# A change to a kernel

A Trainium2 kernel in raw Bass for eight cores. Each change is traced through the code before it is run; then its result is given, and at the end why.

## The inputs

From the reference program:

~~~python
D_MODEL = 1024
BATCH = 2
SEQ = 8192
DEPTH = 1
GRID_W = 64
HEAD_DIM = 64
A_Q_HEADS = 8
A_KV_HEADS = 2
A_GROUP = A_Q_HEADS // A_KV_HEADS
A_WIDTH = A_Q_HEADS * HEAD_DIM
B_HEADS = 4
B_V_DIM = 2 * HEAD_DIM
B_WIDTH = B_HEADS * B_V_DIM
ROPE_THETA = 10000.0
AXIAL_THETA = 10000.0
Q_BLOCK = 128
NORM_EPS = 1e-6
D_FF = -(-8 * D_MODEL // (3 * 256)) * 256
SPLIT_SIZES = (
    A_Q_HEADS * HEAD_DIM,
    A_KV_HEADS * HEAD_DIM,
    A_KV_HEADS * HEAD_DIM,
    B_HEADS * 2 * HEAD_DIM,
    B_HEADS * 2 * HEAD_DIM,
    B_HEADS * B_V_DIM,
    D_MODEL,
    D_MODEL,
)
IN_WIDTH = sum(SPLIT_SIZES)
def setup_inputs(seed: int = 0) -> dict:
    key = jax.random.key(seed)
    ks = jax.random.split(key, 20)
    def nrm(k, shape, scale):
        return jax.random.normal(k, shape, jnp.float32) * scale
    def gain(k, shape):
        return 1.0 + 0.02 * jax.random.normal(k, shape, jnp.float32)
    return {
        "x": nrm(ks[0], (BATCH, SEQ, D_MODEL), 1.0),
        "norm_mix": gain(ks[1], (DEPTH, D_MODEL)),
        "w_in": nrm(ks[2], (DEPTH, D_MODEL, IN_WIDTH), D_MODEL ** -0.5),
        "q_norm_a": gain(ks[3], (DEPTH, HEAD_DIM)),
        "k_norm_a": gain(ks[4], (DEPTH, HEAD_DIM)),
        "lambda_q1": nrm(ks[5], (DEPTH, HEAD_DIM), 0.1),
        "lambda_k1": nrm(ks[6], (DEPTH, HEAD_DIM), 0.1),
        "lambda_q2": nrm(ks[7], (DEPTH, HEAD_DIM), 0.1),
        "lambda_k2": nrm(ks[8], (DEPTH, HEAD_DIM), 0.1),
        "subln_b": gain(ks[9], (DEPTH, B_V_DIM)),
        "w_proj_a": nrm(ks[10], (DEPTH, A_WIDTH, D_MODEL), A_WIDTH ** -0.5),
        "w_proj_b": nrm(ks[11], (DEPTH, B_WIDTH, D_MODEL), B_WIDTH ** -0.5),
        "w_out": nrm(ks[12], (DEPTH, D_MODEL, D_MODEL), D_MODEL ** -0.5),
        "norm_ffn": gain(ks[13], (DEPTH, D_MODEL)),
        "w_gate_ffn": nrm(ks[14], (DEPTH, D_MODEL, D_FF), D_MODEL ** -0.5),
        "w_up_ffn": nrm(ks[15], (DEPTH, D_MODEL, D_FF), D_MODEL ** -0.5),
        "w_down_ffn": nrm(ks[16], (DEPTH, D_FF, D_MODEL), D_FF ** -0.5),
        "norm_final": gain(ks[17], (D_MODEL,)),
    }
~~~

## The kernel

This version passes the check below. Parts that the changes do not touch are left out, as marked.

~~~python
import math
from collections import namedtuple
from contextlib import ExitStack
import numpy as np
import concourse.bass as bass
import concourse.mybir as mybir
from concourse.bass_utils import run_bass_kernel_spmd
F32 = mybir.dt.float32
BF16 = mybir.dt.bfloat16
AF = mybir.ActivationFunctionType
ALU = mybir.AluOpType
AX = mybir.AxisListType
S = 8192
D = 1024
# ... lines 15 to 18 left out
NVEC = 3 * 1024 + 2 * 64 + 256
SBUF_FIRST = 16512
SBUF_END = 229368
NT = S // 128
NQ = NOWN // 128
# ... lines 24 to 27 left out
def bc_mid(ap2d, h):
    (ps, pn), (s, n) = ap2d.ap
    return bass.AP(ap2d.tensor, ap2d.offset, [[ps, pn], [0, h], [s, n]])
def bc_last(ap2d, n):
    (ps, pn), (s, h) = ap2d.ap
    return bass.AP(ap2d.tensor, ap2d.offset, [[ps, pn], [s, h], [0, n]])
def bc_heads(ap3d, h):
    (ps, pn), (s0, n0), (s1, n1) = ap3d.ap
    return bass.AP(ap3d.tensor, ap3d.offset, [[ps, pn], [s0, n0], [0, h], [s1, n1]])
def heads(ap, h):
    return ap.rearrange("p (h d) -> p h d", h=h)
def wview(w, p=128):
    return w.ap().rearrange("(c p) n -> p c n", p=p)
# ... lines 41 to 53 left out
def Sems(nc, es, prefix, names):
    return namedtuple("Sems", names)(*[es.enter_context(nc.semaphore(prefix + n)) for n in names.split()])
def build_program():
    nc = bass.Bass("TRN2", target_bir_lowering=False)
    def din(name, shape, dt=F32):
        return nc.dram_tensor(name, shape, dt, kind="ExternalInput")
    x_all = din("x_all", [S, D])
    tab_all = din("tab_all", [S, 256])
    w_kv = din("w_kv", [D, 1280])
    w_q = din("w_q", [D, 1024])
    w_g = din("w_g", [D, 2048])
# ... lines 65 to 70 left out
    vecs = din("vecs", [1, NVEC])
    subln_col = din("subln_col", [128, 1])
    ident_in = din("ident", [128, 128])
    out = nc.dram_tensor("out", [NOWN, D], F32, kind="ExternalOutput")
    kT_scr = nc.dram_tensor("kT_scr", [128, 5 * S], BF16, kind="Internal")
    vA_scr = nc.dram_tensor("vA_scr", [128, 64 * 130], BF16, kind="Internal")
    vB_scr = nc.dram_tensor("vB_scr", [128, 64 * 512], BF16, kind="Internal")
    g_scr = nc.dram_tensor("g_scr", [NOWN, 2048], BF16, kind="Internal")
    r_scr = nc.dram_tensor("r_scr", [16, 1024], F32, kind="Internal")
    x2_scr = nc.dram_tensor("x2_scr", [NOWN, D], F32, kind="Internal")
    with ExitStack() as es:
        es.enter_context(nc.allow_low_precision("bf16 matmul operands, fp32 accumulation"))
        PS = [es.enter_context(nc.psum_tensor(f"ps{i}", [128, 1024], F32)) for i in range(4)]
        m = SbufMap(nc, SBUF_FIRST)
        vec_b = m.put("vec_b", [128, NVEC], F32)
        ident_f = m.put("ident_f", [128, 128], F32)
        ident = m.put("ident_b", [128, 128], BF16)
# ... lines 88 to 90 left out
        cst = m.put("cst", [128, 16], F32)
        lam_w = m.put("lam_w", [128, 128], F32)
        U1 = m.put("U1", [128, 8, NOWN], BF16)
        U2 = m.put("U2", [128, 12 * NOWN], BF16)
        stage_off = m.off
        gmix_b = vec_b[:, 0:1024]
        gffn_b = vec_b[:, 1024:2048]
        gfin_b = vec_b[:, 2048:3072]
        gq_b = vec_b[:, 3072:3136]
        gk_b = vec_b[:, 3136:3200]
        neglam_col = cst[:, 4:5]
        gcol = cst[:, 5:6]
        eps_col = eps_t[:, 0:1]
        qT_all = U1
        h2T = U1
        oaT = U2[0:64, 0:8 * NOWN].rearrange("p (h n) -> p h n", h=8)
        obT = U2[:, 8 * NOWN:12 * NOWN].rearrange("p (h n) -> p h n", h=4)
        aT = U2[:, 0:22 * 1024].rearrange("p (k n) -> p k n", k=22)
# ... lines 109 to 129 stand in the diff
            dve.tensor_scalar(out=cst[:, 4:5], in0=cst[:, 4:5], scalar1=-LAMBDA_INIT, scalar2=None, op0=ALU.add)
            dve.tensor_scalar(out=cst[:, 5:6], in0=cst[:, 5:6], scalar1=1.0 - LAMBDA_INIT, scalar2=None, op0=ALU.mult).then_inc(c.dve, 1)
        def const_act(act):
            act.wait_ge(c.dve, 2)
            act.activation(out=cst[:, 2:4], in_=cst[:, 0:2], func=AF.Exp).then_inc(c.act, 1)
        NG = NT // 4
        m = SbufMap(nc, stage_off)
        k_xt = m.many(5, "xt", [128, D], F32)
        k_junk = m.put("xjunk", [128, D], BF16)
        k_xg = m.many(3, "xg", [128, D], BF16)
        k_xT = m.many(3, "xT", [128, 8, 128], BF16)
        assert m.off - stage_off >= 16384 + 16640
        k_tab = m.many(3, "tab", [128, 4, 256], F32)
        k_t1 = m.put("t1", [128, 512], F32)
        k_t2 = m.put("t2", [128, 512], F32)
        zA_off = m.off
        k_zA = m.many(2, "zA", [128, 4, 128], F32)
        k_kg = m.put("kg", [128, 4, 128], F32)
# ... lines 148 to 154 left out
        k_rs = m.put("xrs", [128, 64], F32)
        k_postB = m.many(4, "kpostB", [128, 512], BF16)
        postA_off = m.off
        k_postA = m.many(2, "kpostA", [128, 4, 128], BF16)
        vstA = m.many(2, "vstA", [128, 4, 130], BF16)
        Wg = m.put("Wg", [128, 8, 2048], BF16)
        xT_own = U2[:, 0:16384].rearrange("p (t c n) -> p t c n", t=16, c=8)
        Wq = U2[:, 16384:24576].rearrange("p (c n) -> p c n", c=8)
        U1f = U1[:].rearrange("p c n -> p (c n)")
        Wkv = U1f[:, 0:10240].rearrange("p (c n) -> p c n", c=8)
        kst = [U1f[:, 10240:12800].rearrange("p (b n) -> p b n", b=5), U1f[:, 12800:15360].rearrange("p (b n) -> p b n", b=5)]
        vstB = m.many(2, "vstB", [128, 4, 512], BF16)
        kv_end = m.off
        kx = [es.enter_context(nc.semaphore(f"k_xin{i}")) for i in range(5)]
        kt = [es.enter_context(nc.semaphore(f"k_tab{i}")) for i in range(3)]
        kko = [es.enter_context(nc.semaphore(f"k_kout{i}")) for i in range(2)]
        kvo = [es.enter_context(nc.semaphore(f"k_vout{i}")) for i in range(2)]
        k = Sems(nc, es, "k_", "w wq wg ones ssq lnx rsx xg xT xTe z vB zA vA kg sqA hsum hln hrs t2 postB u2 usum postA kT kTe gx")
        KT_SEQ = []
        for it in range(NT + 8):
            if it % 2 == 1 and 0 <= (it - 3) // 2 < NT // 2 and it >= 3:
                KT_SEQ.append((it, "B", (it - 3) // 2))
            if it % 4 == 0 and it >= 8 and (it - 8) // 4 < NG:
                KT_SEQ.append((it, "A", (it - 8) // 4))
        def kt_place(kind, n):
            return [x[1:] for x in KT_SEQ].index((kind, n))
# ... lines 181 to 188 stand in the diff
                    pool.wait_ge(kx[t % 5], 16 * (t // 5 + 1))
# ... lines 190 to 201 stand in the diff
                    pool.tensor_tensor(out=heads(k_kg[:].rearrange("p t c -> p (t c)"), 8), in0=heads(k_zA[g % 2][:].rearrange("p t c -> p (t c)"), 8),
                                       in1=bc_mid(gk_b, 8), op=ALU.mult).then_inc(k.kg, 1)
        def kv_load_tab(sp, g):
            if g >= 3:
                if g - 3 < NG:
                    sp.wait_ge(k.postB, 4 * (g - 2))
                    sp.wait_ge(k.u2, g - 2)
                else:
                    sp.wait_ge(q.postB, 4 * (g - 3 - NG + 1))
                    sp.wait_ge(q.tabx, g - 3 - NG + 1)
            r0 = (g % NG) * 512
            sp.dma_start(out=k_tab[g % 3][:], in_=tab_all.ap()[r0:r0 + 512, :].rearrange("(t p) c -> p t c", p=128)).then_inc(kt[g % 3], 16)
        def kv_store_kT(sp, g):
            sp.wait_ge(k.kTe, 1 + max(kt_place("A", g), kt_place("B", 2 * g + 1)))
            sp.dma_start(out=kT_scr.ap().rearrange("p (b n) -> p b n", b=5)[:, :, g * 512:(g + 1) * 512], in_=kst[g % 2]).then_inc(kko[g % 2], 16)
        def kv_sp(sp):
            for it in range(NT + 12):
                t = it
                if t < NT:
                    if t >= 5:
                        sp.wait_ge(k.xg, t - 4)
# ... lines 223 to 229 stand in the diff
                if it >= 12 and it % 4 == 0 and it // 4 - 3 < NG:
                    g = it // 4 - 3
                    sp.wait_ge(k.vA, 4 * (g + 1))
                    sp.dma_start(out=vA_scr.ap()[:, g * 520:(g + 1) * 520], in_=vstA[g % 2][:].rearrange("p t c -> p (t c)")).then_inc(kvo[g % 2], 16)
                    sp.wait_ge(k.vB, 4 * (g + 1))
                    sp.dma_start(out=vB_scr.ap()[:, g * 2048:(g + 1) * 2048], in_=vstB[g % 2][:].rearrange("p t c -> p (t c)")).then_inc(kvo[g % 2], 16)
                    if g < NG - 1:
                        kv_store_kT(sp, g)
        def kv_z(t):
            zs = t % 2
            return PS[2 * zs][:, 0:512], PS[2 * zs][:, 512:1024], PS[2 * zs + 1][:, 0:256]
        def kv_pe_T(pe, t):
            pe.wait_ge(k.xg, t + 1)
            if t >= 1:
                pe.wait_ge(k.xTe, t)
            for cc in range(8):
                ins = pe.transpose(pT_ap[:, cc * 128:(cc + 1) * 128], k_xg[t % 3][:, cc * 128:(cc + 1) * 128], ident[:])
            ins.then_inc(k.xT, 1)
        def kv_pe_kT(pe, e):
            _, kind, n = KT_SEQ[e]
            if kind == "B":
                pe.wait_ge(k.postB, 2 * n + 2)
            else:
                pe.wait_ge(k.postA, n + 1)
            if e >= 1:
                pe.wait_ge(k.kTe, e)
            if kind == "B":
                for b in range(4):
                    for j in range(2):
                        o = (2 * b + j) * 128
                        ins = pe.transpose(pKT_ap[:, o:o + 128], k_postB[(2 * n + j) % 4][:, b * 128:(b + 1) * 128], ident[:])
            else:
                for j in range(4):
# ... lines 263 to 271 stand in the diff
                    kv_pe_T(pe, t + 1)
                if t < NT:
                    zvB, zkB, zA = kv_z(t)
                    xT = kv_xT(t)
                    pe.wait_ge(k.xTe, t + 1)
                    if t >= 2:
                        pe.wait_ge(k.vB, t - 1)
                        pe.wait_ge(k.vA, t - 1)
                        pe.wait_ge(k.t2, t - 1)
                    for cc in range(8):
                        pe.matmul(zvB, lhsT=xT[:, cc, :], rhs=Wkv[:, cc, 0:512], start=(cc == 0), stop=(cc == 7))
                        pe.matmul(zkB, lhsT=xT[:, cc, :], rhs=Wkv[:, cc, 512:1024], start=(cc == 0), stop=(cc == 7))
                        ins = pe.matmul(zA, lhsT=xT[:, cc, :], rhs=Wkv[:, cc, 1024:1280], start=(cc == 0), stop=(cc == 7))
                    ins.then_inc(k.z, 1)
                if t >= NT:
                    continue
                for e in range(len(KT_SEQ)):
                    if KT_SEQ[e][0] == it:
                        kv_pe_kT(pe, e)
        def kv_pe_rest(pe, it):
            for e in range(len(KT_SEQ)):
                if KT_SEQ[e][0] == it:
                    kv_pe_kT(pe, e)
        def kv_act_xT(act, t):
# ... lines 296 to 298 left out
            act.activation(out=kv_xT(t)[:].rearrange("p c n -> p (c n)") if t >= NQ else kv_xT(t).rearrange("p c n -> p (c n)"),
                           in_=pT_ap, func=AF.Copy).then_inc(k.xTe, 1)
        def kv_act_ssq(act, t):
# ... lines 302 to 305 left out
            if t % 4 == 3:
# ... lines 307 to 311 left out
                act.activation(out=k_ln[:], in_=k_ss[:, four], func=AF.Ln, scale=1.0 / D, bias=eps_col).then_inc(k.lnx, 1)
                act.wait_ge(k.lnx, g + 1)
                act.activation(out=k_rs[:, four], in_=k_ln[:], func=AF.Exp, scale=-0.5).then_inc(k.rsx, 1)
        def kv_act_kT(act, e):
            _, kind, n = KT_SEQ[e]
            g = n // 2 if kind == "B" else n
            act.wait_ge(k.kT, e + 1)
            if g >= 2 and not (kind == "B" and n % 2 == 1):
                act.wait_ge(kko[g % 2], 16 * (g // 2))
            if kind == "B":
                c0 = (n % 2) * 256
                act.activation(out=kst[g % 2][:, 1:5, c0:c0 + 256], in_=pKT_ap.rearrange("p (b n) -> p b n", b=4), func=AF.Copy).then_inc(k.kTe, 1)
            else:
                act.activation(out=kst[g % 2][:, 0, :], in_=pKT_ap[:, 0:512], func=AF.Copy).then_inc(k.kTe, 1)
        def kv_act_norm(act, g):
            act.wait_ge(k.zA, 4 * (g + 1))
            if g >= 1:
                act.wait_ge(k.hsum, g)
            act.activation(out=k_sqA[:], in_=k_zA[g % 2][:].rearrange("p t c -> p (t c)"), func=AF.Square).then_inc(k.sqA, 1)
        def kv_act_hrs(act, g):
            act.wait_ge(k.hsum, g + 1)
            if g >= 1:
                act.wait_ge(k.hrs, g)
            act.activation(out=k_hs[:, 8:16], in_=k_hs[:, 0:8], func=AF.Ln, scale=1.0 / 64, bias=eps_col).then_inc(k.hln, 1)
            act.wait_ge(k.hln, g + 1)
            if g >= 1:
# ... lines 338 to 344 stand in the diff
            for it in range(NT + 8):
                if it + 1 < NT:
                    kv_act_xT(act, it + 1)
                t = it - 1
                if 0 <= t < NT:
                    g = t // 4
                    act.wait_ge(k.z, t + 1)
                    if t % 4 == 0 and g >= 2:
                        act.wait_ge(kvo[g % 2], 32 * (g // 2))
                    act.activation(out=vstB[g % 2][:, t % 4, :], in_=kv_z(t)[0], func=AF.Copy, scale=k_rs[:, t:t + 1]).then_inc(k.vB, 1)
                if it >= 5 and it % 4 == 1 and (it - 5) // 4 < NG:
                    kv_act_norm(act, (it - 5) // 4)
                for e in range(len(KT_SEQ)):
                    if KT_SEQ[e][0] == it - 1 and it - 1 < NT:
                        kv_act_kT(act, e)
                if it >= 6 and it % 4 == 2 and (it - 6) // 4 < NG:
# ... lines 361 to 372 stand in the diff
                    rs = k_rs[:, t:t + 1]
                    tab = k_tab[g % 3]
                    dve.wait_ge(k.z, t + 1)
                    dve.wait_ge(k.rsx, g + 1)
                    if j == 0 and g >= 2:
                        dve.wait_ge(kvo[g % 2], 32 * (g // 2))
                        dve.wait_ge(k.kg, g - 1)
                        dve.wait_ge(k.sqA, g - 1)
                    dve.tensor_scalar(out=k_zA[g % 2][:, j, :], in0=zA[:, 0:128], scalar1=rs, scalar2=None, op0=ALU.mult).then_inc(k.zA, 1)
                    dve.tensor_scalar(out=heads(vstA[g % 2][:, j, :], 2)[:, :, 0:64], in0=heads(zA[:, 128:256], 2), scalar1=rs, scalar2=None,
                                      op0=ALU.mult).then_inc(k.vA, 1)
                    if j == 0:
                        dve.wait_ge(kt[g % 3], 16 * (g // 3 + 1))
                    if t >= 1:
                        dve.wait_ge(k.postB, t)
                    z3, t13, t23 = heads(zkB, 8), heads(k_t1[:], 8), heads(k_t2[:], 8)
                    tc, ts = tab[:, j, 128:192], tab[:, j, 192:256]
# ... lines 390 to 394 left out
                    if t >= 4:
                        dve.wait_ge(k.kT, kt_place("B", (t - 4) // 2) + 1)
                    dve.tensor_tensor(out=k_postB[t % 4][:], in0=k_t1[:], in1=k_t2[:], op=ALU.add).then_inc(k.postB, 1)
                if it >= 5 and it % 4 == 1 and (it - 5) // 4 < NG:
# ... lines 399 to 418 left out
                if it >= 6 and it % 4 == 2 and (it - 6) // 4 < NG:
                    g = (it - 6) // 4
                    dve.wait_ge(k.usum, g + 1)
                    dve.wait_ge(k.hrs, g + 1)
                    if g >= 2:
                        dve.wait_ge(k.kT, kt_place("A", g - 2) + 1)
                    dve.tensor_tensor(out=heads(k_postA[g % 2][:].rearrange("p t c -> p (t c)"), 8), in0=heads(k_u1[:], 8),
                                      in1=bc_last(k_hs[:, 16:24], 64), op=ALU.mult).then_inc(k.postA, 1)
        q_uq = SbufMap(nc, zA_off).put("uq", [128, 4, 512], F32)
        q_tabx = SbufMap(nc, u2_off).put("tabx", [128, 4, 128], F32)
        q_postA = SbufMap(nc, postA_off).put("qpostA", [128, 4, 512], BF16)
        m = SbufMap(nc, kv_end)
        q_hs = m.put("q_hs", [128, 96], F32)
        q_postB = k_postB
        q_sq = k_sqA
        gst = vstB
        gx = m.put("gx", [128, 128], F32)
# ... lines 436 to 450 stand in the diff
            kv_load_tab(sp, NG + 2)
            for n2 in range(NQ):
                if n2 == 4:
# ... lines 454 to 459 stand in the diff
            pool.wait_ge(k.gx, 1)
            pool.wait_ge(k.usum, NG)
            for g in range(NQ // 4):
                pool.wait_ge(kt[(NG + g) % 3], 16 * ((NG + g) // 3 + 1))
                if g >= 1:
                    pool.wait_ge(q.tA, 4 * g)
# ... lines 466 to 477 stand in the diff
        def qg_pe_qT(pe, e):
            _, kind, n = QT_SEQ[e]
            if kind == "B":
                pe.wait_ge(q.postB, 2 * n + 2)
            else:
                pe.wait_ge(q.postA, n // 2 + 1)
            if e >= 1:
                pe.wait_ge(q.qTe, e)
            for b in range(4):
                for j in range(2):
                    o = (2 * b + j) * 128
                    src = q_postB[(2 * n + j) % 4][:, b * 128:(b + 1) * 128] if kind == "B" else q_postA[:, (2 * n + j) % 4, b * 128:(b + 1) * 128]
# ... lines 490 to 496 stand in the diff
                    Z, xT = q_Z[it % 2], xT_own[:, it]
                    if it < 2:
                        pe.wait_ge(k.vB, NT)
                        pe.wait_ge(k.t2, NT)
                    else:
                        pe.wait_ge(q.sq, it - 1)
                        pe.wait_ge(q.tA, it - 1)
                        pe.wait_ge(q.tB, it - 1)
                    for cc in range(8):
                        pe.matmul(Z[:, 0:512], lhsT=xT[:, cc, :], rhs=Wq[:, cc, 0:512], start=(cc == 0), stop=(cc == 7))
                        ins = pe.matmul(Z[:, 512:1024], lhsT=xT[:, cc, :], rhs=Wq[:, cc, 512:1024], start=(cc == 0), stop=(cc == 7))
                    ins.then_inc(q.z, 1)
                if it < 8:
# ... lines 510 to 525 stand in the diff
            if qq == 0:
                if t < 2:
# ... lines 528 to 534 stand in the diff
            act.wait_ge(q.qT, e + 1)
            if e == 0:
                act.wait_ge(k.z, NT)
                act.wait_ge(kko[0], 16 * (NG // 2))
                act.wait_ge(kko[1], 16 * (NG // 2))
            act.activation(out=qT_all[:, b0:b0 + 4, n * 256:(n + 1) * 256], in_=pKT_ap.rearrange("p (b n) -> p b n", b=4), func=AF.Copy).then_inc(q.qTe, 1)
        def qg_act(act):
            gate = 0
            for it in range(NQ + 4):
                if it < NQ:
                    act.wait_ge(q.z, it + 1)
                    if it == 0:
                        act.wait_ge(k.hsum, NG)
                    else:
                        act.wait_ge(q.hsum, it)
                    act.activation(out=q_sq[:], in_=q_Z[it % 2][:, 0:512], func=AF.Square, scale=k_rs[:, it:it + 1]).then_inc(q.sq, 1)
                if it < 8:
                    for e in range(len(KT_SEQ)):
                        if KT_SEQ[e][0] == NT + it:
                            kv_act_kT(act, e)
                if it >= 4 and it % 4 == 0:
                    g = it // 4 - 1
                    act.wait_ge(q.hsum, 4 * (g + 1))
                    if g >= 1:
                        act.wait_ge(q.postA, g)
# ... lines 560 to 576 stand in the diff
            for it in range(NQ + 1):
                if it < NQ:
                    g, j = it // 4, it % 4
                    Z = q_Z[it % 2]
                    rs = k_rs[:, it:it + 1]
                    tab = k_tab[(NG + g) % 3]
                    dve.wait_ge(q.sq, it + 1)
                    if j == 0 and g >= 1:
                        dve.wait_ge(q.hln, g)
                    dve.tensor_reduce(out=q_hs[:, 8 * j:8 * j + 8], in_=heads(q_sq[:], 8), axis=AX.X, op=ALU.add).then_inc(q.hsum, 1)
                    t13, t23 = heads(k_t1[:], 8), heads(k_t2[:], 8)
                    z3 = heads(Z[:, 512:1024], 8)
                    tc, ts = tab[:, j, 128:192], tab[:, j, 192:256]
                    if j == 0:
                        dve.wait_ge(kt[(NG + g) % 3], 16 * ((NG + g) // 3 + 1))
                    if it == 0:
                        dve.wait_ge(k.postB, NT)
                    else:
# ... lines 595 to 600 left out
                    if it < 4:
                        dve.wait_ge(k.kT, kt_place("B", NT // 2 - 2 + it // 2) + 1)
                    else:
                        dve.wait_ge(q.qT, qt_place("B", (it - 4) // 2) + 1)
# ... lines 605 to 618 left out
                if it % 4 == 3:
# ... lines 620 to 622 left out
                    if g >= 1:
                        dve.wait_ge(q.qT, qt_place("A", 2 * g - 1) + 1)
                    else:
                        dve.wait_ge(k.kT, len(KT_SEQ))
                        dve.wait_ge(kvo[0], 32 * (NG // 2))
                        dve.wait_ge(kvo[1], 32 * (NG // 2))
                    dve.tensor_tensor(out=heads(q_postA[:].rearrange("p t c -> p (t c)"), 32), in0=heads(q_uq[:].rearrange("p t c -> p (t c)"), 32),
                                      in1=bc_last(q_hs[:, 64:96], 64), op=ALU.mult).then_inc(q.postA, 1)
        def after_kv(e):
            e.wait_ge(kvo[0], 32 * (NG // 2))
            e.wait_ge(kvo[1], 32 * (NG // 2))
            e.wait_ge(kko[0], 16 * (NG // 2))
            e.wait_ge(kko[1], 16 * (NG // 2))
        def after_qg(e):
            after_kv(e)
            e.wait_ge(q.qTe, len(QT_SEQ))
            e.wait_ge(q.g, 4 * NQ)
            e.wait_ge(q.gst, 4 * NQ)
# ... lines 641 to 646 left out
        for i in range(2):
            kTs.append(m.put(f"kTs{i}", [128, S], BF16))
            Vs.append(m.put(f"Vs{i}", [128, 64 * 130], BF16))
# ... lines 650 to 657 left out
        accL = m.many(2, "accL", [128, 512], F32)
        sel_f = m.put("sel_f", [128, 128], F32)
        Sb = [PS[0], PS[1]]
        O_lo, O_hi = PS[2], PS[3]
        O_ap = PS[2]
        L0_ap, LB_ap = PS[3][:, 0:512], PS[3][:, 512:1024]
        slot_of = {0: 0, 1: 0, 2: 0, 3: 0, 4: 1, 5: 0, 6: 1, 7: 0}
        loads_of = {0: 1, 1: 1, 2: 1, 3: 1, 4: 1, 5: 2, 6: 2, 7: 3}
        akv = [es.enter_context(nc.semaphore(f"a_kv{i}")) for i in range(2)]
        a = Sems(nc, es, "a_", "s p pv lb acc sel oc oev lev rl rout rb oaT L0 L1 lnl r ddx dds dsq ss lnv rsf obT")
        AT_L1, AT_R, AT_DD, AT_SS, AT_RS, AT_OB = 3, 5, 9, 15, 17, 20
        def at_load(sp, u):
            sl = slot_of[u]
            if u < 4:
                sp.dma_start(out=kTs[sl][:], in_=kT_scr.ap()[:, 0:S]).then_inc(akv[sl], 16)
                sp.dma_start(out=Vs[sl][:], in_=vA_scr.ap()).then_inc(akv[sl], 16)
            else:
                sp.dma_start(out=kTs[sl][:], in_=kT_scr.ap()[:, (u - 3) * S:(u - 2) * S]).then_inc(akv[sl], 16)
# ... lines 676 to 684 stand in the diff
                sp.wait_ge(a.rl, ch + 1)
                sp.dma_start(out=r_scr.ap()[ch:ch + 1, :], in_=l_f[64:65, :]).then_inc(a.rout, 16)
                sp.wait_ge(a.rout, 16 * (ch + 1))
                if ch >= 1:
                    sp.wait_ge(a.oaT, ch)
                sp.dma_start(out=dd[0:64, :], in_=bass.AP(r_scr, ch * 1024, [[0, 64], [1, 1024]])).then_inc(a.rb, 16)
            for u in (5, 6, 7):
                done = 3 if u == 5 else u - 2 if u == 6 else 5
                sp.wait_ge(a.pv, (done + 1) * 256)
                at_load(sp, u)
        def at_pe_scores(pe, g):
            u, qc, t = g // 256, (g // 64) % 4, g % 64
            sl = slot_of[u]
            Sg = Sb[g % 2]
            if g % 256 == 0:
                pe.wait_ge(akv[sl], 32 * loads_of[u])
            if g >= 2:
# ... lines 702 to 757 left out
        def at_act_recip(act, n):
# ... lines 759 to 764 left out
            act.activation(out=l_f[:], in_=PS[3][:], func=AF.Ln).then_inc(a.lnl, 1)
            act.wait_ge(a.lnl, n + 1)
            act.activation(out=l_f[:], in_=l_f[:], func=AF.Exp, scale=-1.0).then_inc(a.r, 1)
        def at_act_rs(act, n):
# ... lines 769 to 771 left out
            act.activation(out=lnv[:], in_=L0_ap, func=AF.Ln, scale=1.0 / 128, bias=eps_col).then_inc(a.lnv, 1)
# ... lines 773 to 775 left out
            act.activation(out=rs_f[:], in_=lnv[:], func=AF.Exp, scale=-0.5).then_inc(a.rsf, 1)
        def at_act(act):
            after_qg(act)
            for g in range(NSTEP):
# ... lines 780 to 786 left out
                act.activation(out=p_sb[g % NPB][:], in_=Sb[g % 2][:], func=AF.Exp, scale=0.125).then_inc(a.p, 1)
# ... lines 788 to 883 left out
        mx = [es.enter_context(nc.semaphore(f"m_xin{i}")) for i in range(NP3)]
        mg = [es.enter_context(nc.semaphore(f"m_gin{i}")) for i in range(NP3)]
        mo = [es.enter_context(nc.semaphore(f"m_out{i}")) for i in range(2)]
        p = Sems(nc, es, "m_", "wpa wpb wout ya yb tab ysum yT ypT xo x2 ssq lnx rsx h2 h2tr h2T")
        def mix_pool(pool):
            after_at(pool)
            pool.dma_start(out=Wpa[:], in_=wview(w_pa, 64)).then_inc(p.wpa, 16)
            pool.dma_start(out=Wpb[:], in_=wview(w_pb)).then_inc(p.wpb, 16)
            pool.dma_start(out=Wout[:], in_=wview(w_out)).then_inc(p.wout, 16)
# ... lines 893 to 908 left out
        def mix_pe(pe):
            after_at(pe)
            YA, YB, XO = PS[0], PS[1], PS[2]
            for s_ in range(NQ + 4):
# ... lines 913 to 943 left out
                if 0 <= t < NQ:
# ... lines 945 to 947 left out
                    for cc in range(8):
                        ins = pe.transpose(pT3_ap[:, cc * 128:(cc + 1) * 128], m_yb[t % 2][:, cc * 128:(cc + 1) * 128], ident[:])
                    ins.then_inc(p.yT, 1)
                t = s_ - 4
                if 0 <= t < NQ:
# ... lines 953 to 955 left out
                    for cc in range(8):
                        ins = pe.transpose(pKT_ap[:, cc * 128:(cc + 1) * 128], m_h2[t % 2][:, cc * 128:(cc + 1) * 128], ident[:])
                    ins.then_inc(p.h2tr, 1)
        def mix_act(act):
            after_at(act)
            for s_ in range(NQ + 4):
                t = s_ - 3
                if 0 <= t < NQ:
# ... lines 964 to 971 left out
                    act.activation(out=st[:, 1:2], in_=st[:, 0:1], func=AF.Ln, scale=1.0 / D, bias=eps_col).then_inc(p.lnx, 1)
                    act.wait_ge(p.lnx, t + 1)
                    act.activation(out=st[:, 2:3], in_=st[:, 1:2], func=AF.Exp, scale=-0.5).then_inc(p.rsx, 1)
# ... lines 975 to 984 left out
        def mix_dve(dve):
            after_at(dve)
            YA, YB, XO = PS[0], PS[1], PS[2]
# ... lines 988 to 1031 left out
        fx = [es.enter_context(nc.semaphore(f"f_xin{i}")) for i in range(2)]
        fo = [es.enter_context(nc.semaphore(f"f_out{i}")) for i in range(2)]
        fg = [es.enter_context(nc.semaphore(f"f_wg{i}")) for i in range(2)]
        f = Sems(nc, es, "f_", "wd gu e a y x3 ssq lnx rsx o")
        NIDX = 12
        WIDTH = [512, 512, 512, 512, 512, 256]
        def ff_pairs(idx):
            return 44 * (idx // 6) + 8 * (idx % 6)
        def ff_pool(pool):
            after_mix(pool)
            for idx in range(NIDX):
                i, sc = idx % 2, idx % 6
                w, c0 = WIDTH[sc], sc * 512
                if idx >= 2:
                    pool.wait_ge(f.gu, ff_pairs(idx - 1))
                pool.dma_start(out=Wgs[i][:, :, 0:w], in_=wview(w_gate)[:, :, c0:c0 + w]).then_inc(fg[i], 16)
                pool.dma_start(out=Wus[i][:, :, 0:w], in_=wview(w_up)[:, :, c0:c0 + w]).then_inc(fg[i], 16)
                if idx == 0:
                    pool.dma_start(out=Wd[:], in_=wview(w_down)).then_inc(f.wd, 16)
# ... lines 1051 to 1066 left out
        def ff_pe(pe):
            after_mix(pe)
            n = 0
            for idx in range(NIDX):
                grp, sc, i = idx // 6, idx % 6, idx % 2
                pe.wait_ge(fg[i], 32 * (idx // 2 + 1))
                for kk in range(WIDTH[sc] // 128):
                    cols = slice(kk * 128, (kk + 1) * 128)
                    for hf in range(2):
                        GU = PS[n % 2]
# ... lines 1077 to 1085 left out
                if sc == 5:
                    for tt in range(8):
                        t = grp * 8 + tt
                        Y = PS[2 + t % 2]
# ... lines 1090 to 1100 left out
        def ff_act(act):
            after_mix(act)
            n = 0
            for grp in range(2):
                for _ in range(44):
# ... lines 1106 to 1108 left out
                    act.activation(out=f_e[n % 2][:], in_=PS[n % 2][:, 0:512], func=AF.Silu).then_inc(f.e, 1)
                    n += 1
                for tt in range(8):
# ... lines 1112 to 1118 left out
                    act.activation(out=f_st[:, 1:2], in_=f_st[:, 0:1], func=AF.Ln, scale=1.0 / D, bias=eps_col).then_inc(f.lnx, 1)
                    act.wait_ge(f.lnx, t + 1)
                    act.activation(out=f_st[:, 2:3], in_=f_st[:, 1:2], func=AF.Exp, scale=-0.5).then_inc(f.rsx, 1)
        def ff_dve(dve):
            after_mix(dve)
            n = 0
            for grp in range(2):
                for j in range(44):
                    kk, hf = j // 2, j % 2
                    dve.wait_ge(f.e, n + 1)
                    if grp == 1 and j == 0:
                        dve.wait_ge(f.y, 8)
                    dve.tensor_tensor(out=aT[:, kk, hf * 512:(hf + 1) * 512], in0=f_e[n % 2][:], in1=PS[n % 2][:, 512:1024], op=ALU.mult).then_inc(f.a, 1)
                    n += 1
                for tt in range(8):
                    t = grp * 8 + tt
                    i = t % 2
                    dve.wait_ge(f.y, t + 1)
                    dve.wait_ge(fx[i], 16 * (t // 2 + 1))
                    if t >= 1:
                        dve.wait_ge(f.o, t)
                    dve.tensor_tensor(out=f_x3[:], in0=PS[2 + t % 2][:], in1=f_x2[i][:], op=ALU.add).then_inc(f.x3, 1)
                    dve.wait_ge(f.rsx, t + 1)
                    if t >= 2:
# ... lines 1143 to 1149 stand in the diff
        mix_sp(sp)
        ff_sp(sp)
        kv_pool(pool)
        qg_pool(pool)
        mix_pool(pool)
        ff_pool(pool)
        kv_pe(pe)
        qg_pe(pe)
# ... lines 1158 to 1164 stand in the diff
        mix_act(act)
        ff_act(act)
        const_dve(dve)
        kv_dve(dve)
        qg_dve(dve)
        at_dve(dve)
        mix_dve(dve)
        ff_dve(dve)
    return nc
_NC_CACHE = {}
def _rope_tab(ang):
    c, s = np.cos(ang), np.sin(ang)
    return np.concatenate([c, c], axis=1), np.concatenate([-s, s], axis=1)
def _host_inputs(inputs):
    f = lambda a: np.ascontiguousarray(np.asarray(a, dtype=np.float32))
    x = f(inputs["x"])
    w_in = f(inputs["w_in"])[0]
    w_kv = np.concatenate([w_in[:, 1792:2304], w_in[:, 1280:1792], w_in[:, 512:640], w_in[:, 640:768]], axis=1)
    order = [0, 4, 1, 5, 2, 6, 3, 7]
    aq = np.concatenate([w_in[:, h * 64:(h + 1) * 64] for h in order], axis=1)
    w_q = np.concatenate([aq, w_in[:, 768:1280]], axis=1)
    w_g = w_in[:, 2304:4352]
    vecs = np.concatenate([f(inputs["norm_mix"])[0], f(inputs["norm_ffn"])[0], f(inputs["norm_final"]),
# ... lines 1188 to 1199 left out
    common = {
        "w_kv": np.ascontiguousarray(w_kv), "w_q": np.ascontiguousarray(w_q), "w_g": np.ascontiguousarray(w_g),
        "w_pa": f(inputs["w_proj_a"])[0], "w_pb": f(inputs["w_proj_b"])[0], "w_out": f(inputs["w_out"])[0],
        "w_gate": f(inputs["w_gate_ffn"])[0], "w_up": f(inputs["w_up_ffn"])[0], "w_down": f(inputs["w_down_ffn"])[0],
        "vecs": np.ascontiguousarray(vecs), "subln_col": np.ascontiguousarray(f(inputs["subln_b"])[0][:, None]),
        "ident": np.eye(128, dtype=np.float32),
    }
    in_maps = []
    for c in range(8):
# ... lines 1209 to 1213 left out
        in_maps.append(m)
# ... lines 1215 to 1226 left out
~~~

## The check

Each version is built for the chip and then run in the instruction-level simulator with its race detector on. The run must end, and the outputs must be finite and agree with the reference within bounds. A version can fail by a data race, a semaphore race, a deadlock, NaN or inf, wrong values, a read of memory that it has not written, or a refusal by the build. The simulator fills memory that was never written with NaN and refuses most reads of bytes that still belong to an earlier tile.

## Change 1, to the kernel above

~~~diff
--- before.py
+++ after.py
@@ -109,21 +109,26 @@
         pT_ap = PS[1][:, 512:1024].bitcast(BF16)
         pKT_ap = PS[3][:, 512:1024].bitcast(BF16)
         pT3_ap = PS[3][:, 0:512].bitcast(BF16)
-        c = Sems(nc, es, "c_", "loaded dve act")
+        c = Sems(nc, es, "c_", "idin gmix loaded ident dve act")
         def const_sp(sp):
-            sp.dma_start(out=vec_b[:], in_=bass.AP(vecs, 0, [[0, 128], [1, NVEC]])).then_inc(c.loaded, 16)
-            sp.dma_start(out=ident_f[:], in_=ident_in.ap()).then_inc(c.loaded, 16)
+            sp.dma_start(out=ident_f[:], in_=ident_in.ap()).then_inc(c.idin, 16)
+            sp.dma_start(out=vec_b[:, 0:1024], in_=bass.AP(vecs, 0, [[0, 128], [1, 1024]])).then_inc(c.gmix, 16)
+        def const_rest_sp(sp):
+            sp.dma_start(out=vec_b[:, 1024:NVEC], in_=bass.AP(vecs, 1024, [[0, 128], [1, NVEC - 1024]])).then_inc(c.loaded, 16)
             sp.dma_start(out=cst[:, 5:6], in_=subln_col.ap()).then_inc(c.loaded, 16)
         def const_dve(dve):
             dve.memset(ones_f[:], 1.0)
             dve.memset(ones_b[:], 1.0)
             dve.memset(eps_t[:], EPS)
-            dve.wait_ge(c.loaded, 48)
-            dve.tensor_copy(ident[:], ident_f[:])
+            dve.wait_ge(c.idin, 16)
+            dve.tensor_copy(ident[:], ident_f[:]).then_inc(c.ident, 1)
+        def const_lam_dve(dve):
+            dve.wait_ge(c.loaded, 32)
             dve.tensor_tensor(out=lam_w[:, 0:64], in0=vec_b[:, 3200:3264], in1=vec_b[:, 3264:3328], op=ALU.mult)
             dve.tensor_tensor(out=lam_w[:, 64:128], in0=vec_b[:, 3328:3392], in1=vec_b[:, 3392:3456], op=ALU.mult).then_inc(c.dve, 1)
             dve.wait_ge(c.dve, 1)
             dve.tensor_reduce(out=cst[:, 0:2], in_=lam_w[:].rearrange("p (a n) -> p a n", a=2), axis=AX.X, op=ALU.add).then_inc(c.dve, 1)
+        def const_lam2_dve(dve):
             dve.wait_ge(c.act, 1)
             dve.tensor_tensor(out=cst[:, 4:5], in0=cst[:, 3:4], in1=cst[:, 2:3], op=ALU.subtract).then_inc(c.dve, 1)
             dve.wait_ge(c.dve, 3)
@@ -181,8 +186,9 @@
         def kv_xT(t):
             return xT_own[:, t] if t < NQ else k_xT[t % 3]
         def kv_pool(pool):
-            pool.dma_start(out=Wkv, in_=wview(w_kv)).then_inc(k.w, 16)
-            pool.wait_ge(c.loaded, 48)
+            for c0, c1 in ((0, 512), (512, 1024), (1024, 1280)):
+                pool.dma_start(out=Wkv[:, :, c0:c1], in_=wview(w_kv)[:, :, c0:c1]).then_inc(k.w, 16)
+            pool.wait_ge(c.gmix, 16)
             for it in range(NT + 5):
                 t = it
                 if t < NT:
@@ -190,12 +196,14 @@
                     if t >= 3:
                         pool.wait_ge(k.xT, t - 2)
                     pool.tensor_tensor(out=k_xg[t % 3][:], in0=k_xt[t % 5][:], in1=gmix_b, op=ALU.mult).then_inc(k.xg, 1)
-                if it == 8:
-                    pool.dma_start(out=Wq, in_=wview(w_q)).then_inc(k.wq, 16)
-                if it == 16:
-                    pool.dma_start(out=Wg[:], in_=wview(w_g)).then_inc(k.wg, 16)
+                if 10 <= it < 18:
+                    pool.dma_start(out=Wq[:, it - 10, :], in_=wview(w_q)[:, it - 10, :]).then_inc(k.wq, 16)
+                if 20 <= it < 60 and it % 5 == 0:
+                    pool.dma_start(out=Wg[:, it // 5 - 4, :], in_=wview(w_g)[:, it // 5 - 4, :]).then_inc(k.wg, 16)
                 if it >= 8 and it % 4 == 0:
                     g = it // 4 - 2
+                    if g == 0:
+                        pool.wait_ge(c.loaded, 32)
                     pool.wait_ge(k.zA, 4 * (g + 1))
                     if g >= 1:
                         pool.wait_ge(k.u2, g)
@@ -223,7 +231,12 @@
                         sp.wait_ge(k.ssq, t - 4)
                     sp.dma_start(out=k_xt[t % 5][:], in_=x_all.ap()[t * 128:(t + 1) * 128, :]).then_inc(kx[t % 5], 16)
                 if it == 0:
+                    const_sp(sp)
+                if it == 3:
+                    sp.wait_ge(k.w, 48)
                     kv_load_tab(sp, 0)
+                    const_rest_sp(sp)
+                if it == 7:
                     kv_load_tab(sp, 1)
                 if it >= 12 and it % 4 == 0:
                     kv_load_tab(sp, it // 4 - 1)
@@ -263,9 +276,9 @@
                     ins = pe.transpose(pKT_ap[:, j * 128:(j + 1) * 128], k_postA[n % 2][:, j, :], ident[:])
             ins.then_inc(k.kT, 1)
         def kv_pe(pe):
-            pe.wait_ge(c.dve, 1)
+            pe.wait_ge(c.ident, 1)
             kv_pe_T(pe, 0)
-            pe.wait_ge(k.w, 16)
+            pe.wait_ge(k.w, 48)
             for it in range(NT + 8):
                 t = it
                 if t + 1 < NT:
@@ -338,7 +351,7 @@
                 act.wait_ge(k.postA, g)
             act.activation(out=k_hs[:, 16:24], in_=k_hs[:, 8:16], func=AF.Exp, scale=-0.5).then_inc(k.hrs, 1)
         def kv_act(act):
-            act.wait_ge(c.dve, 1)
+            act.wait_ge(c.ident, 1)
             for t in range(4):
                 kv_act_ssq(act, t)
             kv_act_xT(act, 0)
@@ -361,12 +374,16 @@
                     kv_act_hrs(act, (it - 6) // 4)
                 if it + 4 < NT:
                     kv_act_ssq(act, it + 4)
+                if it == 10:
+                    const_act(act)
         def kv_dve(dve):
             dve.memset(vstA[0][:], 1.0)
             dve.memset(vstA[1][:], 1.0).then_inc(k.ones, 1)
             dve.wait_ge(k.ones, 1)
             for it in range(NT + 8):
                 t = it - 1
+                if it == 9:
+                    const_lam_dve(dve)
                 if 0 <= t < NT:
                     g, j = t // 4, t % 4
                     _, zkB, zA = kv_z(t)
@@ -436,15 +453,18 @@
         qout = [es.enter_context(nc.semaphore(f"q_gout{i}")) for i in range(2)]
         q = Sems(nc, es, "q_", "z g gst sq hsum hln hrs tabx tB postB tA usum postA qT qTe")
         q_Z = [PS[0], PS[2]]
-        q_G = [PS[1][:, 0:512], PS[3][:, 0:512]]
-        QG_AFTER = [3 * (j + 1) for j in range(NQ)]
+        q_G = [PS[1][:, 0:512], PS[3][:, 0:512], PS[1][:, 512:1024]]
+        QG_AFTER = [3 * (j + 1) for j in range(NQ)] + [52, 56, 60, 64]
         QT_SEQ = []
         for it in range(NQ + 4):
-            if it % 2 == 1 and it >= 3 and (it - 3) // 2 < NQ // 2:
-                QT_SEQ.append((it, "B", (it - 3) // 2))
-            if it % 4 == 2 and it >= 6 and (it - 6) // 4 < NQ // 4:
-                QT_SEQ.append((it, "A", 2 * ((it - 6) // 4)))
-                QT_SEQ.append((it, "A", 2 * ((it - 6) // 4) + 1))
+            if it % 2 == 0 and 2 <= it <= NQ:
+                QT_SEQ.append((it, "B", it // 2 - 1))
+            if it % 4 == 1 and it >= 5:
+                QT_SEQ.append((it, "A", (it - 5) // 2))
+            if it % 4 == 3 and it >= 7 or it == NQ + 2:
+                QT_SEQ.append((it, "A", (it - 5) // 2))
+        QT_SEQ = [x for x in QT_SEQ if x != (NQ + 3, "A", 7)]
+        QT_SEQ = [(it, kind, 7 if it == NQ + 2 else n) for it, kind, n in QT_SEQ]
         def qt_place(kind, n):
             return [x[1:] for x in QT_SEQ].index((kind, n))
         def qg_sp(sp):
@@ -454,6 +474,10 @@
                     kv_store_kT(sp, NG - 1)
                 if n2 == 6:
                     kv_load_tab(sp, NG + 3)
+                if n2 == 8:
+                    after_kv(sp)
+                    sp.wait_ge(k.z, NT)
+                    at_load(sp, 0)
                 sp.wait_ge(q.gst, 4 * (n2 + 1))
                 sp.dma_start(out=g_scr.ap()[n2 * 128:(n2 + 1) * 128, :], in_=gst[n2 % 2][:].rearrange("p t c -> p (t c)")).then_inc(qout[n2 % 2], 16)
         def qg_pool(pool):
@@ -466,12 +490,14 @@
                 pool.tensor_tensor(out=q_tabx[:], in0=k_tab[(NG + g) % 3][:, :, 0:128], in1=bc_mid(gx[:], 4), op=ALU.mult).then_inc(q.tabx, 1)
         def qg_pe_gate(pe, n):
             t, qq = n // 4, n % 4
-            G = q_G[n % 2]
+            G = q_G[n % 3]
             if n == 0:
-                pe.wait_ge(k.wg, 16)
+                pe.wait_ge(k.wg, 128)
                 pe.wait_ge(k.vA, NT)
-            if n >= 2:
-                pe.wait_ge(q.gst, n - 1)
+            if n == 2:
+                pe.wait_ge(k.xTe, NT)
+            if n >= 3:
+                pe.wait_ge(q.gst, n - 2)
             for cc in range(8):
                 ins = pe.matmul(G, lhsT=xT_own[:, t, cc, :], rhs=Wg[:, cc, qq * 512:(qq + 1) * 512], start=(cc == 0), stop=(cc == 7))
             ins.then_inc(q.g, 1)
@@ -490,7 +516,7 @@
                     ins = pe.transpose(pKT_ap[:, o:o + 128], src, ident[:])
             ins.then_inc(q.qT, 1)
         def qg_pe(pe):
-            pe.wait_ge(k.wq, 16)
+            pe.wait_ge(k.wq, 128)
             gate = 0
             for it in range(NQ + 4):
                 if it < NQ:
@@ -510,16 +536,13 @@
                     kv_pe_rest(pe, NT + it)
                     if it == 7:
                         pe.wait_ge(k.kTe, len(KT_SEQ))
-                upto = QG_AFTER[it] if it < NQ else 48 + 4 * (it - NQ + 1)
-                while gate < upto:
+                qg_pe_gate(pe, gate)
+                for e in range(len(QT_SEQ)):
+                    if QT_SEQ[e][0] == it:
+                        qg_pe_qT(pe, e)
+                for gate in range(gate + 1, QG_AFTER[it]):
                     qg_pe_gate(pe, gate)
-                    gate += 1
-                for e in range(len(QT_SEQ)):
-                    if QT_SEQ[e][0] == it - 2:
-                        qg_pe_qT(pe, e)
-            for e in range(len(QT_SEQ)):
-                if QT_SEQ[e][0] > NQ + 1:
-                    qg_pe_qT(pe, e)
+                gate = QG_AFTER[it]
         def qg_act_gate(act, n):
             t, qq = n // 4, n % 4
             act.wait_ge(q.g, n + 1)
@@ -528,7 +551,7 @@
                     act.wait_ge(kvo[t], 32 * (NG // 2))
                 else:
                     act.wait_ge(qout[t % 2], 16 * (t // 2))
-            act.activation(out=gst[t % 2][:, qq, :], in_=q_G[n % 2], func=AF.Sigmoid, scale=k_rs[:, t:t + 1]).then_inc(q.gst, 1)
+            act.activation(out=gst[t % 2][:, qq, :], in_=q_G[n % 3], func=AF.Sigmoid, scale=k_rs[:, t:t + 1]).then_inc(q.gst, 1)
         def qg_act_qT(act, e):
             _, kind, n = QT_SEQ[e]
             b0 = 4 if kind == "B" else 0
@@ -560,17 +583,15 @@
                     act.activation(out=q_hs[:, 32:64], in_=q_hs[:, 0:32], func=AF.Ln, scale=1.0 / 64, bias=eps_col).then_inc(q.hln, 1)
                     act.wait_ge(q.hln, g + 1)
                     act.activation(out=q_hs[:, 64:96], in_=q_hs[:, 32:64], func=AF.Exp, scale=-0.5).then_inc(q.hrs, 1)
-                upto = QG_AFTER[it] if it < NQ else 48 + 4 * (it - NQ + 1)
-                while gate < upto:
+                qg_act_gate(act, gate)
+                for e in range(len(QT_SEQ)):
+                    if QT_SEQ[e][0] == it:
+                        qg_act_qT(act, e)
+                for gate in range(gate + 1, QG_AFTER[it]):
                     qg_act_gate(act, gate)
-                    gate += 1
-                for e in range(len(QT_SEQ)):
-                    if QT_SEQ[e][0] == it - 2:
-                        qg_act_qT(act, e)
-            for e in range(len(QT_SEQ)):
-                if QT_SEQ[e][0] > NQ + 1:
-                    qg_act_qT(act, e)
+                gate = QG_AFTER[it]
         def qg_dve(dve):
+            const_lam2_dve(dve)
             dve.tensor_copy(gx[:, 0:64], gq_b)
             dve.tensor_copy(gx[:, 64:96], vec_b[:, 3104:3136])
             dve.tensor_copy(gx[:, 96:128], vec_b[:, 3072:3104]).then_inc(k.gx, 1)
@@ -676,9 +697,6 @@
                 sp.dma_start(out=Vs[sl][:, 0:64 * 128].rearrange("p (t c) -> p t c", c=128),
                              in_=vB_scr.ap().rearrange("p (t c) -> p t c", c=512)[:, :, (u - 4) * 128:(u - 3) * 128]).then_inc(akv[sl], 16)
         def at_sp(sp):
-            after_kv(sp)
-            sp.wait_ge(k.z, NT)
-            at_load(sp, 0)
             after_qg(sp)
             at_load(sp, 4)
             for ch in range(16):
@@ -1143,7 +1161,6 @@
                         dve.wait_ge(fo[i], 16 * (t // 2))
                     dve.scalar_tensor_tensor(out=f_o[i][:], in0=f_x3[:], scalar=f_st[:, 2:3], in1=gfin_b, op0=ALU.mult, op1=ALU.mult).then_inc(f.o, 1)
         sp, pool, pe, act, dve = nc.sync, nc.gpsimd, nc.tensor, nc.scalar, nc.vector
-        const_sp(sp)
         kv_sp(sp)
         qg_sp(sp)
         at_sp(sp)
@@ -1158,7 +1175,6 @@
         at_pe(pe)
         mix_pe(pe)
         ff_pe(pe)
-        const_act(act)
         kv_act(act)
         qg_act(act)
         at_act(act)
~~~

### Trace

1. Hunks, in order.
 - Constants: `c.loaded` (48) splits into `c.idin`, `c.gmix`, `c.loaded` (32) and `c.ident`. The lambda work becomes `const_lam_dve` and `const_lam2_dve`.
 - `kv_pool`: Wkv comes in three DMAs (`k.w` 48), Wq in eight (`k.wq` 128), Wg in eight (`k.wg` 128). A `c.loaded` wait is added at g == 0.
 - `kv_sp`: constants at it 0, tab 0 and the remaining vectors at it 3, tab 1 at it 7.
 - `kv_pe`, `kv_act`: wait on `c.ident`; `const_act` moves to it 10. `kv_dve`: `const_lam_dve` at it 9.
 - Q stage: `q_G` gets a third bank, PS[1][:, 512:1024]. `QG_AFTER` has 20 entries and `QT_SEQ` is rebuilt.
 - `qg_sp`: takes `at_load(sp, 0)` at n2 == 8, with its three waits; `at_sp` loses them.
 - `qg_pe`, `qg_act`: one gate, then this `it`'s qT entries, then the other gates. The "it - 2" delay is gone.
 - `qg_dve`: begins with `const_lam2_dve`.
 - Main: the `const_sp` and `const_act` calls go.

2. Constants. Is any vec_b column read before it lands? gmix_b is read by Pool after `pool.wait_ge(c.gmix, 16)`. gk_b is read by Pool at it 8, where g is 0 and `pool.wait_ge(c.loaded, 32)` stands. DVE reads 3200:3456 after its own wait for 32. Two DMAs of 16 make exactly 32, so the full count means both landed. The identity is copied after `c.idin`, and PE waits for `c.ident`. ACT reads eps_t, which a memset ahead of that copy on DVE's FIFO writes. Closed.

3. Start-up cycles. sp at it 3 waits for `k.w` 48; Pool issues those three DMAs first and waits for nothing before them. x tiles 0 to 3 are already queued by then. DVE needs tab 0 at it 1, and sp reaches it 3 without depending on DVE. Tab 1 at it 7 needs `k.xg` 3 and `k.ssq` 3, which tiles 0 to 2 give. `const_act` at it 10 waits for `c.dve` 2, raised by DVE at it 9. DVE's earlier work at t = 7 needs only z 8 and rsx 2, which ACT serves before it 10. `const_lam2_dve` needs `c.act` 1, raised long before. No cycle here.

4. Weights. `k.wq` and `k.wg` are waited only at 128 = 8 × 16, the whole sum, so no partial count can satisfy them. it 10..17 gives Wq chunks 0..7; it 20, 25, ..., 55 gives Wg chunks 0..7. The destination chunks are disjoint.

5. Third gate bank. PS[1][:, 512:1024] is also pT_ap. `pe.wait_ge(k.xTe, NT)` at n == 2 covers ACT's last read. For n >= 3, slot n % 3 last held gate n-3, and `q.gst` n-2 counts that read. The bank is safe.

6. Gate counts with NQ = 16. it 0: gate 0, then 1 and 2; `gate` = 3. it 1: 3, then 4 and 5. it 2: 6, then 7 and 8. it 16: 48, then 49 to 51. it 19: 60, then 61 to 63. PE and ACT use the same list, so 64 gates run on both.

7. The new `QT_SEQ`. B n stands at it 2n+2, so B0 is at it 2 and B7 at it 16. A entries: 5→0, 7→1, 9→2, 11→3, 13→4, 15→5, 17→6, 18→7; the entry (19, A, 7) is dropped. That is 16 entries, each once, matching `after_qg`'s count. The first entry, e = 0, is B0 and now runs at it 2. Earlier it ran at it 5, since its 3 was matched against it - 2.

8. Do the waits of e = 0 hold at it 2? PE: postB 2 comes from DVE tiles 0 and 1, whose Z was issued at it 0 and 1. That can be met. ACT in `qg_act_qT` has, for e == 0:
 `act.wait_ge(k.z, NT)`, `act.wait_ge(kko[0], 16 * (NG // 2))`, `act.wait_ge(kko[1], 16 * (NG // 2))`.
 NG = 16, so `kko[1]` must reach 128, the sum of the stores of g = 1, 3, ..., 15. The store of g = 15 is therefore required.

9. Who issues the store of g = 15? `kv_sp` excludes it by `if g < NG - 1`. `qg_sp` does it at n2 == 4 with `kv_store_kT(sp, NG - 1)`. That call waits for `k.kTe` at 1 + max(place(A, 15), place(B, 31)). KT_SEQ ends A14 at 64, B31 at 65, A15 at 68, so the bound is the full length, 48.

10. Who raises `k.kTe` for A15? ACT. `kv_act` takes entries only while `it - 1 < NT`, that is up to position 63. Position 68 is taken in `qg_act`, where `KT_SEQ[e][0] == NT + it`, at it 4. ACT is one FIFO, and its e = 0 wait stands at it 2. ACT thus waits at it 2 for a store that needs ACT's own eviction at it 4.

11. Could the store come by another route? sp must first pass n2 = 0 to 3, each with `sp.wait_ge(q.gst, 4 * (n2 + 1))`. ACT at it 2 has finished gates 0 to 6, so `q.gst` stands at 7. sp passes n2 = 0 (4) and halts at n2 = 1, which needs 8; gate 7 lies behind ACT's blocked wait. A second cycle closes over the same wait. No other printed line raises `kko[1]`, so it stays at 112.

12. Was the old order free of this? At it 5 ACT had evicted A15 at it 4, and it ran gates to `QG_AFTER[5]` = 18 before qT, so sp's 16 was met. The move alone makes the cycle.

13. Remaining place: pKT_ap. At PE it 4, A15 is followed by gate 12, which waits only for `q.gst` 10 (gate 9, ACT it 3), and then by B1, which waits for `q.qTe` 1 and postB 4. No printed line makes B1 wait for ACT's read of A15, a possible race on PS[3]'s second bank. B1 needs `q.qTe` 1, which never comes, so that race is not reached.

14. Weighing. The race in step 13 lies behind the cycle. The cycle of steps 8 to 11 does not depend on timing: ACT stops at it 2, sp at n2 = 1, and PE soon after for lack of `q.gst`. The forecast is a deadlock on every schedule.

Verdict before the run: it deadlocks (chance of passing: 2 in 100).

### Result

The version deadlocked.

~~~text
DeadlockException: Deadlock detected!
simulate(): machine quiescent with 5 timeline(s) still parked — deadlock:
  Core 0: ACT waits for SP, SP waits for ACT.
  Core 0: ACT is stuck at I-24671 (EventSemaphore, just before kernel.py:563): k_kout1 (Sem115) is 112 and must be >= 128. SP I-497 (DMACopy, kernel.py:224) would add 16, but comes 7 instructions after I-490, where SP is stuck.
  Core 0: SP is stuck at I-490 (EventSemaphore, just before kernel.py:482): q_gst (Sem149) is 7 and must be >= 8. ACT I-24674 (Activation, kernel.py:554) would add 1, but comes 3 instructions after I-24671, where ACT is stuck; 56 more instructions would add to it.
  Core 0: PL is stuck at I-1059 (EventSemaphore, just before kernel.py:490): q_tA (Sem157) is 3 and must be >= 4. DVE I-34968 (TensorScalarPtr, kernel.py:634) would add 1, but comes 12 instructions after I-34956, where DVE is stuck; 12 more instructions would add to it.
  Core 0: DVE is stuck at I-34956 (EventSemaphore, just before kernel.py:607): q_sq (Sem150) is 3 and must be >= 4. ACT I-24680 (Activation, kernel.py:573) would add 1, but comes 9 instructions after I-24671, where ACT is stuck; 12 more instructions would add to it.
  Core 0: PE is stuck at I-4127 (EventSemaphore, just before kernel.py:502): q_gst (Sem149) is 7 and must be >= 8. ACT I-24674 (Activation, kernel.py:554) would add 1, but comes 3 instructions after I-24671, where ACT is stuck; 56 more instructions would add to it.
~~~

## Trying a fix

Steps 8 to 11 found it: ACT, at it 2, needs `k_kout1` 128 and has 112; SP would issue that store after passing `q_gst` 8, which stands at 7. The repair must start `QT_SEQ` after A15's eviction and gate 15. Step 13's missing PE wait is mended too.

~~~diff
--- before.py
+++ after.py
@@ -465,5 +465,5 @@
                 QT_SEQ.append((it, "A", (it - 5) // 2))
         QT_SEQ = [x for x in QT_SEQ if x != (NQ + 3, "A", 7)]
-        QT_SEQ = [(it, kind, 7 if it == NQ + 2 else n) for it, kind, n in QT_SEQ]
+        QT_SEQ = [(max(it, 5), kind, 7 if it == NQ + 2 else n) for it, kind, n in QT_SEQ]
         def qt_place(kind, n):
             return [x[1:] for x in QT_SEQ].index((kind, n))
@@ -510,4 +510,6 @@
             if e >= 1:
                 pe.wait_ge(q.qTe, e)
+            else:
+                pe.wait_ge(k.kTe, len(KT_SEQ))
             for b in range(4):
                 for j in range(2):
~~~

B0, B1 and A0 now run at it 5. ACT has evicted A15 at it 4 and gate 15 raises `q.gst` to 16, so SP reaches the last store. DVE tile 4 needs B0 and tile 6 needs B1; PE issues both before Z 6, so the ring does not close a cycle. PE's new wait for 48 evictions protects `pKT_ap`. The remaining risk is a hidden race in the later stages, which the first run did not reach. Chance of passing: 82 in 100.

The patched version passed the check.

The patched version passed the check and was not run on a chip. It cures the cycle and gives up part of the change: B0 moves from it 2 to it 5, B1 from 4 to 5. "must start `QT_SEQ` after [...] gate 15" is false: gate 15 is needed only while the store stays at `n2 == 4`; moved to `n2 == 3`, the store would need 12 gates. PE's added wait repeats an order: gate 15 already waits `q.gst` 13, raised after A15's eviction. No run tested it alone.

## Why change 1 failed

The rule comes from the code: an engine issues in order, so nothing behind a blocked wait runs, and a count that this wait needs cannot rest on later work of the same engine. Before the change the `it - 2` delay protected these lines: it put A15's eviction and the gates that SP awaits ahead of B0.

A chip would hang too: the Trainium skill's page on debugging hangs lists an unsatisfiable set of semaphore waits as a cause (not run).

The trace in hindsight. The forecast was right, by the right cause. Steps 8 and 11 decided it. Step 3 is false in "needs only z 8 and rsx 2": at t = 7 DVE also waits `k.postB` 7 and `k.kT` 2 (B1 stands at place 1), without effect here. Step 3's claim that start-up has no cycle is borne out: the run reached the Q stage. Step 1 is false in "its three waits": `after_kv` holds four waits and `k.z` is a fifth, without effect here. Step 10's cycle is real in the code but not in the message, since SP stopped earlier. Step 13's race was not reached in the first run. The patched version lacks it: B0, at it 5, comes behind A15's eviction at it 4, by gate 15's wait and by the added wait for `k.kTe` 48.

To carry over. When work is moved earlier on an in-order queue, take each wait it carries and find whether the producer's own queue needs, directly or through other queues, a count that the same engine raises only behind that wait.
